# A change to a kernel

A Trainium2 kernel in raw Bass. Each change is traced through the code before it is run; then its result is given, and at the end why.

## The inputs

From the reference program:

~~~python
D_MODEL = 1024
BATCH = 1
SEQ = 512
DEPTH = 2
DEC_BATCH = 8
DEC_SEQ = 16
PAST_LEN = 1024
CHUNK = 64
N_MIXERS = 2
N_GLA_LAYERS = (DEPTH + 1) // 2
N_GDN_LAYERS = DEPTH // 2
DEEPNORM_ALPHA = (2.0 * DEPTH) ** 0.25
DEEPNORM_BETA = (8.0 * DEPTH) ** -0.25
LN_EPS = 1e-5
RMS_EPS = 1e-6
L2_EPS = 1e-6
FFN_RES = 0.5
GLA_HEADS = 4
GLA_DK = D_MODEL // 2 // GLA_HEADS
GLA_DV = D_MODEL // GLA_HEADS
GLA_GATE_RANK = 16
GLA_GATE_TAU = 16.0
GLA_QK_W = GLA_HEADS * GLA_DK
GLA_V_W = GLA_HEADS * GLA_DV
GLA_IN = 2 * GLA_QK_W + 2 * GLA_V_W
GDN_HEAD_DIM = 128
GDN_QK_HEADS = D_MODEL // GDN_HEAD_DIM
GDN_V_HEADS = 2 * GDN_QK_HEADS
GDN_KEY_W = GDN_QK_HEADS * GDN_HEAD_DIM
GDN_VAL_W = GDN_V_HEADS * GDN_HEAD_DIM
GDN_CONV = 4
GDN_CONV_DIM = 2 * GDN_KEY_W + GDN_VAL_W
GDN_IN = GDN_CONV_DIM + GDN_VAL_W + 2 * GDN_V_HEADS
D_FF = ((8 * D_MODEL // 3 + 127) // 128) * 128
kernel_name = 'hybrid_gla_gdn_macaron_stream_step'
~~~

The reference program's inputs, by name, type and shape:

~~~text
x_prompt: float32 [1, 512, 1024]
x_sample: float32 [8, 16, 1024]
state_gla: float32 [8, 1, 4, 128, 256]
state_gdn: float32 [8, 1, 16, 128, 128]
state_gdn_conv: float32 [8, 1, 3, 4096]
ln_g: float32 [2, 3, 1024]
ln_b: float32 [2, 3, 1024]
ffn1_w_gu: float32 [2, 1024, 5632]
ffn1_w_d: float32 [2, 2816, 1024]
ffn2_w_gu: float32 [2, 1024, 5632]
ffn2_w_d: float32 [2, 2816, 1024]
gla_w_in: float32 [1, 1024, 3072]
gla_w_a1: float32 [1, 1024, 16]
gla_w_a2: float32 [1, 16, 512]
gla_b_a: float32 [1, 512]
gla_norm_g: float32 [1, 256]
gla_w_o: float32 [1, 1024, 1024]
gdn_w_in: float32 [1, 1024, 6176]
gdn_conv_w: float32 [1, 4, 4096]
gdn_a_log: float32 [1, 16]
gdn_dt_bias: float32 [1, 16]
gdn_norm_g: float32 [1, 128]
gdn_w_o: float32 [1, 2048, 1024]
~~~

## The kernel

This version passes the check below. Parts that the changes do not touch are left out, as marked.

~~~python
from contextlib import ExitStack
import numpy as np
import concourse.bass as bass
from concourse import mybir
F32 = mybir.dt.float32
F32R = mybir.dt.float32r
U32 = mybir.dt.uint32
ALU = mybir.AluOpType
ACT = mybir.ActivationFunctionType
P = 128
D = 1024
KT = D // P
SEQ = 512
STREAMS, SLEN = 8, 16
TOK = SEQ + STREAMS * SLEN
TT = TOK // P
HALF = TOK // 2
PT = SEQ // P
# ... lines 19 to 24 left out
GLA_CHUNK = 64
NCK = SEQ // GLA_CHUNK
# ... lines 27 to 31 left out
HIST = CONV - 1
XPW = HIST + SEQ + STREAMS * (HIST + SLEN)
# ... lines 34 to 41 left out
CH_GLA = GLA_HEADS * 6 + KT
CH_GDN = 2 * (GDN_KH // 2 * 6 + KT)
N_CHUNKS = sum({"ffn": CH_FFN, "gla": CH_GLA, "gdn": CH_GDN}[kind] for kind, _ in PLAN)
C_ID, C_ONES, C_L128, C_L64, C_L16, C_NEG128, C_NEG16, C_BO16 = (P * i for i in range(8))
# ... lines 46 to 51 stand in the diff
    row, col = t[:, None], t[None, :]
    out = np.zeros((P, N_CONST), np.float32)
    out[:, C_ID:C_ID + P] = row == col
    out[:, C_ONES:C_ONES + P] = 1.0
    for at, n in ((C_L128, P), (C_L64, GLA_CHUNK), (C_L16, SLEN)):
        out[:, at:at + P] = (row <= col) & (row // n == col // n)
    out[:, C_NEG128:C_NEG128 + P] = np.where(out[:, C_L128:C_L128 + P] > 0, 0.0, NEG)
    out[:, C_NEG16:C_NEG16 + P] = np.where(out[:, C_L16:C_L16 + P] > 0, 0.0, NEG)
    out[:, C_BO16:C_BO16 + P] = row // SLEN == col // SLEN
    for lv in range(LEVELS):
        s = 2 ** lv
        lower = (row // (2 * s) == col // (2 * s)) & ((row // s) % 2 == 1) & ((col // s) % 2 == 0)
# ... lines 64 to 69 stand in the diff
    with ExitStack() as ctx:
        def sb(name, shape, dt=F32):
            return ctx.enter_context(nc.sbuf_tensor(name, shape, dt))
        x = sb("x", [P, KT, TOK])
# ... lines 74 to 80 left out
        cs = sb("cs", [P, N_CONST])
        lnc = sb("lnc", [P, DEPTH * 3, 2, KT])
        nrm = sb("nrm", [P, 4])
# ... lines 84 to 86 left out
        hist = sb("hist", [P, GDN_KH, 4 * STREAMS * HIST])
        newh = sb("newh", [P, GDN_KH, 4 * (STREAMS + 1) * HIST])
        work = sb("work", [P, 16384])
        gem = ctx.enter_context(nc.psum_tensor("gem", [P, 2, 2, 512], F32))
        msc = ctx.enter_context(nc.psum_tensor("msc", [P, 4, 512], F32))
        def view(at, *shape):
            n = int(np.prod(shape))
            v = work[:, at:at + n]
            if len(shape) == 1:
                return v
            names = "abcd"[:len(shape)]
            return v.rearrange(f"p ({' '.join(names)}) -> p {' '.join(names)}",
                               **{k: s for k, s in zip(names[1:], shape[1:])})
        def const(at, n=P):
            return cs[:, at:at + n]
        ident, ones = const(C_ID), const(C_ONES)
# ... lines 103 to 109 left out
            def at(self, step, j=0):
                return (number(step) * self.per + (j + 1 + self.before)) * self.by
# ... lines 112 to 134 left out
        def load_start(sp):
# ... lines 136 to 139 left out
            for dst, src in ((cs[:], consts), (lnc[:], ln_cols), (nrm[:], norm_cols)):
                sp.dma_start(dst, src).then_inc(inputs_loaded.sem, inputs_loaded.by)
        N_IN = 3
        def pe_tile(pe, T, par, kts, rh, rl, before=None):
# ... lines 144 to 269 left out
        def dve_down(dve, ph, b_down, scale, stats):
            def body(i):
                for par in range(2):
# ... lines 273 to 275 left out
                    dve.scalar_tensor_tensor(out=halves(xt), in0=halves(xt), scalar=scale, in1=slot(par),
                                             op0=ALU.mult, op1=ALU.add).then_inc(evacuated[par].sem, 1)
# ... lines 278 to 285 left out
                    else:
                        dve.wait_ge(sum_ready.sem, sum_ready.at(k - 1, 1))
                        dve.tensor_tensor(zsum, zsum, xt, ALU.add).then_inc(sum_ready.sem, sum_ready.by)
                        dve.wait_ge(sq_ready.sem, sq_ready.at(k))
                        dve.tensor_tensor(zsqs, zsqs, zsq, ALU.add).then_inc(sum_ready.sem, sum_ready.by)
# ... lines 291 to 331 left out
        def dve_ln(dve, ph):
# ... lines 333 to 342 left out
            dve.tensor_scalar(tmp5, tmp5, 0.0, eps, ALU.max, ALU.add).then_inc(stat_step.sem, stat_step.by)
# ... lines 344 to 385 left out
        pair = [flat[:, 0:TOK], flat[:, 2 * 512:2 * 512 + TOK]]
        def tiles5(ap):
            return ap.rearrange("p (t n) -> p t n", t=TT)
        def col(t, n=P):
            return slice(t * n, (t + 1) * n)
        def bc(ap, n):
            return ap.unsqueeze(2).broadcast_to([P, ap.shape[1], n])
# ... lines 393 to 396 left out
        def pe_tile_parts(pe, T, par, parts, need=None):
# ... lines 398 to 418 left out
        def pe_projection(pe, b_down, ready, last_step):
            def down(i):
                for par in range(2):
# ... lines 422 to 426 left out
                    pe_tile(pe, tile(b_down, 2, i, par), par, KT, hh, hl, before=need)
# ... lines 428 to 440 left out
        a_ket = view(12 * TOK, TT, P)
        a_att = view(13 * TOK, TT, P)
        a_vt = view(14 * TOK, TT, 2 * P)
        a_lah = view(16 * TOK, TT, P)
# ... lines 445 to 451 stand in the diff
        a_rank = view(10 * TOK, TOK)
        a_abs = view(8 * TOK, 2, 512)
        a_w1 = view(18 * TOK, KT, RANK)
        a_w2 = view(18 * TOK + 128, 512)
        a_b = view(18 * TOK + 640, 512)
        a_ss, a_std = small[:, 40:45], small[:, 48:53]
# ... lines 458 to 464 stand in the diff
        a_sst = Signal("gla_state_stored", per=2, by=16)
        GLA_ORDER = (4, 5, 0, 1, 2, 3)
        def gla_tile(i, j):
            return tile(base["gla", 0] + 4, 6, i, GLA_ORDER.index(j))
        def pe_gla(pe, occ):
# ... lines 470 to 482 left out
            for t in range(TT):
# ... lines 484 to 486 left out
                pe.matmul(bank, a_rank[0:RANK, col(t)], a_w2[0:RANK, :], start=True, stop=False)
# ... lines 488 to 491 left out
            def body(i, last=False):
                h = i
                def parts(a, b):
                    for n in range(a, b):
                        j = GLA_ORDER[n // KT]
                        if not (last and j < 4):
                            pe_tile_parts(pe, gla_tile(i, j), n // KT % 2, [n % KT])
# ... lines 499 to 520 left out
                for n in range(NCK):
# ... lines 522 to 528 left out
                    if n >= 2:
                        pe.wait_ge(gla["state"].sem, gla["state"].at(h, n - 2))
                    pe.matmul(msc[:, 2 + c, 0:2 * P], a_ket[rows, t, :], a_vt[rows, t, :],
                                     start=True, stop=True)\
                       .then_inc(gla["u_mm"].sem, gla["u_mm"].by)
                    if n == 0:
                        pe.wait_ge(gla["s_zero"].sem, gla["s_zero"].at(h))
                    else:
                        pe.wait_ge(gla["state"].sem, gla["state"].at(h, n - 1))
                    pe.matmul(msc[rows, t % 2, 0:2 * P], a_qd[:, n * GLA_CHUNK:(n + 1) * GLA_CHUNK], a_s,
                                     start=False, stop=True, skip_group_check=True)\
                       .then_inc(gla["o_mm"].sem, gla["o_mm"].by)
                    if n < 7:
                        parts(16 + 3 * n, 19 + 3 * n)
                pe.wait_ge(a_sld.sem, a_sld.at(h))
                pe.wait_ge(gla["state"].sem, gla["state"].at(h, NCK - 1))
                for d in range(2):
                    for s in range(STREAMS):
                        c0 = SEQ + s * SLEN
                        mm = pe.matmul(msc[:, 2, d * P + s * SLEN:d * P + (s + 1) * SLEN], a_sin[:, s, d, :],
                                       a_qd[:, c0:c0 + SLEN], start=True, stop=True)
                mm.then_inc(gla["qs_mm"].sem, gla["qs_mm"].by)
                parts(37, 40)
                pe.wait_ge(gla["o"].sem, gla["o"].at(h, PT - 2))
                pe.wait_ge(gla["qs"].sem, gla["qs"].at(h))
                pe.matmul(msc[:, 0, 0:2 * P], a_att[:, PT, :], a_vt[:, PT, :], start=True, stop=True,
                          skip_group_check=True)
                for d in range(2):
                    mm = pe.matmul(msc[:, 0, d * P:(d + 1) * P], a_f[:, d, :], ident, start=False, stop=True,
# ... lines 558 to 575 stand in the diff
                    for t in range(TT):
                        mm = pe.transpose(pair[d][:, col(t)], a_o[:, t, d * P:(d + 1) * P], ident)
                    mm.then_inc(gla["og_mm"].sem, gla["og_mm"].by)
            gla_loop(pe, body)
            pe_projection(pe, b + GLA_HEADS * 6, gla["split"], GLA_HEADS - 1)
        def v_tile(i, j):
            return tile(base["gla", 0], 6, i, j)
# ... lines 583 to 586 left out
        def act_gla(act, occ):
# ... lines 588 to 609 left out
            def body(i, last=False):
# ... lines 611 to 622 left out
                act.dma_start(a_sin.rearrange("p s d n -> p s (d n)"), gla_s[h]).then_inc(a_sld.sem, a_sld.by)
                act.wait_ge(gla["v_mm"].sem, gla["v_mm"].at(h, 0))
                act.copy(a_vt[:, :, 0:P], tiles5(pair[1])).then_inc(gla["v"].sem, gla["v"].by)
                act.wait_ge(gla["v_mm"].sem, gla["v_mm"].at(h, 1))
                act.copy(a_vt[:, :, P:2 * P], tiles5(pair[0])).then_inc(gla["v"].sem, gla["v"].by)
# ... lines 628 to 634 left out
                act.copy(a_ket, tiles5(pair[0])).then_inc(gla["ke"].sem, gla["ke"].by)
                tile_out(1)
                for n in range(NCK):
                    if n % 2:
                        act.wait_ge(gla["o_mm"].sem, gla["o_mm"].at(h, n))
# ... lines 640 to 642 left out
                act.wait_ge(gla["qs_mm"].sem, gla["qs_mm"].at(h))
                act.copy(a_f, msc[:, 2, 0:2 * P].rearrange("p (d n) -> p d n", d=2)).then_inc(gla["qs"].sem, gla["qs"].by)
                tile_out(4)
                act.wait_ge(gla["mid"].sem, gla["mid"].at(h))
                act.copy(a_o[:, PT, :], msc[:, 0, 0:2 * P]).then_inc(gla["o"].sem, gla["o"].by)
                for t in range(TT):
# ... lines 649 to 651 left out
                    ins = act.activation(a_sq, a_o[:, t, :], ACT.Square, accum_out=a_ss[:, t:t + 1])
                    ins.then_inc(gla["sq"].sem, 1)
# ... lines 654 to 656 left out
                act.wait_ge(gla["s_new"].sem, gla["s_new"].at(h, 1))
                act.dma_start(gla_s_out[h], a_sin.rearrange("p s d n -> p s (d n)")).then_inc(a_sst.sem, a_sst.by)
# ... lines 659 to 662 left out
        def dve_gla(dve, occ):
# ... lines 664 to 670 left out
            def body(i, last=False):
# ... lines 672 to 675 left out
                dve.tensor_copy(a_bs, pair[0]).then_inc(gla["bs"].sem, gla["bs"].by)
# ... lines 677 to 697 left out
                dve.memset(a_s, 0.0).then_inc(gla["s_zero"].sem, gla["s_zero"].by)
                dve.copy_predicated(a_att[:, 0:PT, :], over_tiles(const(C_L64), PT).bitcast(U32),
                                    tiles5(pair[1])[:, 0:PT, :])
                dve.copy_predicated(a_att[:, PT, :], const(C_L16).bitcast(U32), pair[1][:, SEQ:TOK])\
                   .then_inc(gla["att"].sem, gla["att"].by)
                for n in range(NCK):
                    dve.wait_ge(gla["u_mm"].sem, gla["u_mm"].at(h, n))
                    dve.wait_ge(gla["o_mm"].sem, gla["o_mm"].at(h, n))
                    end = (n + 1) * GLA_CHUNK - 1
                    if n == 0:
                        dve.wait_ge(gla["s_zero"].sem, gla["s_zero"].at(h))
                    else:
                        dve.wait_ge(gla["state"].sem, gla["state"].at(h, n - 1))
                    dve.scalar_tensor_tensor(out=a_s, in0=a_s, scalar=a_e[:, end:end + 1],
                                                    in1=msc[:, 2 + n % 2, 0:2 * P], op0=ALU.mult, op1=ALU.add)\
                       .then_inc(gla["state"].sem, gla["state"].by)
# ... lines 714 to 731 stand in the diff
                dve.wait_ge(gla["std"].sem, gla["std"].at(h))
                dve.reciprocal(a_std, a_std).then_inc(gla["rs"].sem, gla["rs"].by)
                dve.wait_ge(gla["rs"].sem, gla["rs"].at(h))
                dve.tensor_tensor(a_o, a_o, bc(a_std, 2 * P), ALU.mult).then_inc(gla["on"].sem, gla["on"].by)
                for d in range(2):
                    dve.wait_ge(gla["og_mm"].sem, gla["og_mm"].at(h, d))
                    dve.wait_ge(evacuated[d].sem, evacuated[d].at(half(gla_tile(i, 4 + d))))
                    if d:
                        dve.wait_ge(gla["split"].sem, gla["split"].at(h, 0))
                    dve.scalar_tensor_tensor(out=a_og, in0=pair[d], scalar=nrm[:, d:d + 1], in1=a_z[d],
                                                    op0=ALU.mult, op1=ALU.mult)\
                       .then_inc(gla["og"].sem, gla["og"].by)
# ... lines 744 to 747 left out
        def split_hidden(dve, src, slot_pair, d, step, S):
            to = slot_pair * 2 + d
            k = step * 2 + (d + (0 if S is gla else 2 * GLA_HEADS))
            dve.wait_ge(S["og"].sem, S["og"].at(step, d))
            dve.tensor_copy(hh[:, to, :], src).then_inc(split_hi.sem, 1)
            dve.wait_ge(split_hi.sem, k + 1)
            dve.tensor_tensor(hl[:, to, :], src, hh[:, to, :].bitcast(F32), ALU.subtract)\
               .then_inc(S["split"].sem, S["split"].by)
        NU = 2 * TT
        d_in = [view(j * TOK, TOK) for j in range(4)]
        d_xp, d_acc = view(4 * TOK, XPW), view(4 * TOK + XPW, XPW)
        AT = 4 * TOK + 2 * XPW
        d_qk = view(AT + TOK, TOK)
        d_qt = view(AT, TT, P)
        d_z = [view(AT, TOK), d_qk]
        AT += 2 * TOK
        d_kq = view(AT, 2, TOK)
        AT += 2 * TOK
        d_kt = view(AT, TT, P)
        AT += TOK
        d_vt = view(AT, 2, TT, P)
        AT += 2 * TOK
        d_at = view(AT, NU, P)
        AT += NU * P
        d_og = [view(AT - NU * P, TOK), view(AT - NU * P + TOK, TOK)]
        d_U = view(AT, NU, P)
        AT += NU * P
        d_dt = view(AT, NU, P)
        d_o = view(AT, TT, 2, P)
# ... lines 777 to 783 stand in the diff
        d_s = view(AT, 2, P)
        assert AT + 2 * P <= 16384
        d_sqs = small[:, 64:64 + P]
# ... lines 787 to 790 left out
        d_egs = gq[:, at2:at2 + STREAMS * GDN_VH].rearrange("p (s h) -> p s h", s=STREAMS)
        at2 += STREAMS * GDN_VH
        d_hq = gq[:, at2:at2 + NQ * TT * 2].rearrange("p (a t h) -> p a t h", a=NQ, t=TT)
        at2 += NQ * TT * 2
        d_hegs = gq[:, at2:at2 + STREAMS * 2].rearrange("p (s h) -> p s h", s=STREAMS)
        at2 += STREAMS * 2
        d_ss, d_rs = gq[:, at2:at2 + NU], gq[:, at2 + NU:at2 + 2 * NU]
        d_os, d_ors = gq[:, at2 + 2 * NU:at2 + 3 * NU], gq[:, at2 + 3 * NU:at2 + 4 * NU]
        at2 += 4 * NU
# ... lines 800 to 807 left out
            return d_hq[:, GN.index(name), t, v:v + 1]
        gdn = {n: Signal("gdn_" + n, per=p) for n, p in dict(
            ab_mm=1, gates=7, gact=5, cum_mm=1, cact=3, copied=1, zero=1, cum=1, neg=1, conv_h=1,
# ... lines 811 to 821 stand in the diff
        hist_stored = Signal("hist_stored", by=16)
        Z_PARTS = 4 * KT
        LEVEL_PARTS = {1: (18, 19), 2: (19, 24), 3: (24, 26), 4: (26, 26), 5: (26, 30), 6: (30, 32)}
        SEQ_PARTS = ((32, 33, 34, 35), (35, 35, 36, 37), (37, 37, 38, 39), (39, 39, 40, 40))
        CHAINS = ((slice(0, 4), 0, LEVELS), (slice(4, 8), 2, LEVELS), (slice(8, 10), 0, STREAM_LEVELS))
# ... lines 827 to 830 left out
        def unit(v, t):
            return 4 * v + t if t < PT else 8 + v
# ... lines 833 to 838 left out
        for lv, c, us, bank, n in chain_items():
# ... lines 840 to 845 left out
        def pe_gdn(pe, occ):
# ... lines 847 to 853 left out
            for t in range(TT):
                for k in range(KT):
                    mm = pe.matmul(msc[:, 0, t * 32:(t + 1) * 32], x[:, k, col(t)], d_wab[:, k, :],
# ... lines 857 to 860 left out
            for t in range(TT):
                pe.matmul(msc[:, 1, t * 16:(t + 1) * 16], const(C_L128 if t < PT else C_L16), d_gq[:, 0, t, :],
                          start=True, stop=True)
            for t in range(TT):
                pe.matmul(msc[:, 2, t * 16:(t + 1) * 16], ones if t < PT else const(C_BO16), d_gq[:, 0, t, :],
                          start=True, stop=True)
            for s in range(STREAMS):
                mm = pe.matmul(msc[:, 3, s * 16:(s + 1) * 16],
                               cs[:, C_M8 + s:C_M8 + s + 1].broadcast_to([P, P]), d_gq[:, 0, PT, :],
# ... lines 870 to 874 left out
            def body(hf, i, last=False):
                s = i + 4 * hf
                def parts(a, b):
                    for n in range(Z_PARTS if last else 0, 6 * KT):
# ... lines 879 to 885 stand in the diff
                pe.wait_ge(conv_act.sem, conv_act.at(s * 4 + 1))
                transposes(pe, pair[1], d_in[1], gdn["qk_mm"])
                parts(1, 8)
                for j, free in ((0, gdn["qt"]), (1, gdn["kt"])):
                    pe.wait_ge(conv_act.sem, conv_act.at(s * 4 + 2 + j))
                    pe.wait_ge(free.sem, free.at(s))
                    transposes(pe, pair[j], d_in[2 + j], gdn["v_mm"])
                parts(8, 9)
                pe.wait_ge(gdn["v"].sem, gdn["v"].at(s, 0))
                transposes(pe, pair[0], d_qt.rearrange("p t n -> p (t n)"), gdn["kq_mm"])
                pe.wait_ge(gdn["v"].sem, gdn["v"].at(s, 1))
                transposes(pe, pair[1], d_kt.rearrange("p t n -> p (t n)"), gdn["kq_mm"])
                parts(9, 11)
                pe.wait_ge(gdn["kq"].sem, gdn["kq"].at(s, 1))
                for out, j, signal in ((0, 0, gdn["kk_mm"]), (1, 1, gdn["qkm_mm"])):
                    for t in range(TT):
                        mm = pe.matmul(pair[out][:, col(t)], d_kq[:, 0, col(t)], d_kq[:, j, col(t)],
                                       start=True, stop=True)
                    mm.then_inc(signal.sem, signal.by)
                parts(11, 12)
                pe.wait_ge(gdn["hq"].sem, gdn["hq"].at(s))
                for v, free, j in ((0, gdn["kk"], 1), (1, gdn["qkm"], 0)):
                    pe.wait_ge(free.sem, free.at(s, j))
                    for t in range(TT):
                        tri, neg = (C_L128, C_NEG128) if t < PT else (C_L16, C_NEG16)
# ... lines 911 to 925 left out
                for lv in range(1, LEVELS):
                    def product_p(c):
# ... lines 928 to 932 left out
                        before = [(lv - 1, c)] + {0: [(lv - 1, 2)] if lv > 1 else [], 1: [], 2: [(lv, 0)]}[c]
                        pe.wait_ge(gdn["u"].sem, gdn["u"].at(s, max(ML[k] for k in before if k in ML)))
# ... lines 935 to 972 left out
                ks, qs, tw, o = (msc[:, j, 0:2 * P] for j in range(4))
                for t in range(PT):
                    if t == 0:
                        pe.wait_ge(gdn["s_zero"].sem, gdn["s_zero"].at(s))
                        pe.wait_ge(gdn["u"].sem, gdn["u"].at(s, ML[LEVELS - 1, 1]))
                    else:
                        pe.wait_ge(gdn["state"].sem, gdn["state"].at(s, t - 1))
# ... lines 980 to 1004 left out
                    parts(b, c)
                    pe.wait_ge(gdn["vn"].sem, gdn["vn"].at(s, t))
                    pe.wait_ge(gdn["att"].sem, gdn["att"].at(s, 1))
                    if t == PT - 1:
                        pe.wait_ge(gdn["w"].sem, gdn["w"].at(s, PT))
                    for v in range(2):
                        mm = pe.matmul(o[:, col(v)], d_at[:, unit(v, t), :], d_vn[:, v, :], start=True, stop=True)
                    mm.then_inc(gdn["o_mm"].sem, gdn["o_mm"].by)
                    pe.wait_ge(gdn["ke"].sem, gdn["ke"].at(s, t))
                    for v in range(2):
                        mm = pe.matmul(ks[:, col(v)], d_ke[:, v, :], d_vn[:, v, :], start=True, stop=True)
                    mm.then_inc(gdn["su_mm"].sem, gdn["su_mm"].by)
                    parts(c, d)
                pe.wait_ge(gdn["a"].sem, gdn["a"].at(s, PT))
                for v in range(2):
                    mm = pe.matmul(tw[:, col(v)], d_U[:, unit(v, PT), :], d_ws[:, v, :], start=True, stop=True)
                mm.then_inc(gdn["tw_mm"].sem, gdn["tw_mm"].by)
                parts(40, 41)
                pe.wait_ge(gdn["vn"].sem, gdn["vn"].at(s, PT))
                pe.wait_ge(gdn["o"].sem, gdn["o"].at(s, PT - 1))
                for v in range(2):
                    mm = pe.matmul(o[:, col(v)], d_at[:, unit(v, PT), :], d_vn[:, v, :], start=True, stop=True)
                mm.then_inc(gdn["o_mm"].sem, gdn["o_mm"].by)
# ... lines 1028 to 1053 stand in the diff
        def proj_start(hf):
            return base["gdn", 0] + (4 + 4 * 6 if hf == 0 else CH_GDN - KT)
        def gdn_loop(eng, hf, body):
            n = GDN_KH // 2 - hf
# ... lines 1058 to 1061 left out
        def act_gdn(act, occ):
            b = base["gdn", 0]
            def conv_in(T, par, tilenum, first):
# ... lines 1065 to 1069 left out
                act.copy(d_xp[:, XS0:XPW].rearrange("p (s n) -> p s n", s=STREAMS)[:, :, HIST:],
                                gem[:, par, 1, SEQ - HALF:HALF].rearrange("p (s n) -> p s n", s=STREAMS))\
# ... lines 1072 to 1104 left out
            def body(hf, i, last=False):
# ... lines 1106 to 1110 left out
                def tile_out(j):
# ... lines 1112 to 1118 left out
                    act.activation(halves(d_z[j - 4]), slot(j % 2), ACT.Silu).then_inc(evacuated[j % 2].sem, evacuated[j % 2].by)
                    act_split(act, T, j % 2)
                for j in range(2):
                    act.wait_ge(gdn["qk_mm"].sem, gdn["qk_mm"].at(s, j))
                    for t in range(TT):
# ... lines 1124 to 1126 left out
                        ins = act.activation(d_sqs, pair[j][:, col(t)], ACT.Square, accum_out=d_ss[:, k:k + 1])
                        ins.then_inc(gdn["sq"].sem, gdn["sq"].by)
# ... lines 1129 to 1131 left out
                for j in range(2):
                    act.wait_ge(gdn["v_mm"].sem, gdn["v_mm"].at(s, j))
                    act.copy(d_vt[:, j], tiles5(pair[j])).then_inc(gdn["v"].sem, gdn["v"].by)
                for j in range(2):
                    act.wait_ge(gdn["kq_mm"].sem, gdn["kq_mm"].at(s, j))
                    act.copy(d_kq[:, 1 - j, :], pair[j]).then_inc(gdn["kq"].sem, gdn["kq"].by)
                act.wait_ge(gdn["qkm_mm"].sem, gdn["qkm_mm"].at(s))
                act.copy(d_qk, pair[1]).then_inc(gdn["qkm"].sem, gdn["qkm"].by)
                for v in range(2):
                    act.wait_ge(gdn["dt_mm"].sem, gdn["dt_mm"].at(s, v))
                    for t in range(TT):
                        ins = act.activation(d_dt[:, unit(v, t), :], pair[v][:, col(t)], ACT.Exp,
                                             bias=num("ngc", t, v))
                    ins.then_inc(gdn["dt"].sem, gdn["dt"].by)
# ... lines 1146 to 1159 left out
                act.dma_start(d_sin, gdn_s[s]).then_inc(d_sld.sem, d_sld.by)
                tile_out(3)
                def squares(t):
                    for v in range(2):
                        k = 2 * t + v
                        act.wait_ge(gdn["o"].sem, gdn["o"].at(s, t))
                        if k:
                            act.wait_ge(gdn["osq"].sem, gdn["osq"].at(s, k - 1))
                        act.activation(d_sqs, d_o[:, t, v, :], ACT.Square, accum_out=d_os[:, k:k + 1])\
                           .then_inc(gdn["osq"].sem, gdn["osq"].by)
                def from_state(t):
                    act.wait_ge(gdn["ks_mm"].sem, gdn["ks_mm"].at(s, t))
                    for v in range(2):
                        src = msc[:, 1, col(v)] if t < PT else msc[:, 2, col(2 + v)]
                        ins = act.activation(d_o[:, t, v, :], src, ACT.Copy, scale=num("eg", t, v))
                    ins.then_inc(gdn["a"].sem, gdn["a"].by)
                def new_values(t):
                    act.wait_ge(gdn["tw_mm"].sem, gdn["tw_mm"].at(s, t))
                    for v in range(2):
                        ins = act.activation(d_vn[:, v, :], msc[:, 2, col(v)], ACT.Copy, scale=num("beta", t, v))
                    ins.then_inc(gdn["vn"].sem, gdn["vn"].by)
# ... lines 1181 to 1197 left out
                act.wait_ge(gdn["oss"].sem, gdn["oss"].at(s))
                act.activation(d_ors, d_os, ACT.Sqrt).then_inc(gdn["ostd"].sem, gdn["ostd"].by)
                tile_out(4)
                tile_out(5)
                act.wait_ge(gdn["s_new"].sem, gdn["s_new"].at(s, 1))
                act.dma_start(gdn_s_out[s], d_sin).then_inc(d_sst.sem, d_sst.by)
# ... lines 1204 to 1207 left out
        def dve_gdn(dve, occ):
            b = base["gdn", 0]
            def conv(T, par, tilenum, head, j, first=False, taps=range(CONV)):
# ... lines 1211 to 1218 left out
                for r in taps:
                    tap = convw[:, head, j * CONV + r:j * CONV + r + 1]
                    src = d_xp[:, r:r + XPW - HIST]
                    dst = d_acc[:, 0:XPW - HIST]
                    if r == 0:
                        ins = dve.tensor_scalar(dst, src, tap, None, ALU.mult)
                    else:
                        dve.wait_ge(conv_step.sem, conv_step.at(tilenum, r - 1))
                        ins = dve.scalar_tensor_tensor(out=dst, in0=src, scalar=tap, in1=dst, op0=ALU.mult,
                                                       op1=ALU.add)
                    ins.then_inc(conv_step.sem, conv_step.by)
# ... lines 1230 to 1233 left out
                dve.tensor_copy(new[:, 1:, :], seg[:, :, SLEN:SLEN + HIST]).then_inc(conv_done.sem, conv_done.by)
# ... lines 1235 to 1241 left out
            dve.tensor_tensor(d_y, ab[:, :, 0:GDN_VH], dtb, ALU.add).then_inc(gdn["gates"].sem, gdn["gates"].by)
            dve.tensor_copy(d_gq[:, 1], ab[:, :, GDN_VH:]).then_inc(gdn["gates"].sem, gdn["gates"].by)
            dve.wait_ge(gdn["gact"].sem, gdn["gact"].at(0, 2))
            dve.scalar_tensor_tensor(out=d_y, in0=d_y, scalar=0.0, in1=d_l, op0=ALU.max, op1=ALU.add)\
# ... lines 1246 to 1248 left out
            dve.tensor_tensor(d_y, d_y, d_adt[:, 0, :].unsqueeze(1).broadcast_to([P, TT, GDN_VH]), ALU.mult)\
# ... lines 1250 to 1253 left out
            dve.tensor_scalar(d_gq[:, 1], d_gq[:, 1], 1.0, None, ALU.add).then_inc(gdn["gates"].sem, gdn["gates"].by)
# ... lines 1255 to 1263 left out
            dve.wait_ge(gdn["cum"].sem, gdn["cum"].at(0))
            dve.tensor_tensor(d_gq[:, 3], d_glast, cum, ALU.subtract).then_inc(gdn["copied"].sem, gdn["copied"].by)
            dve.wait_ge(gdn["cact"].sem, gdn["cact"].at(0, 2))
# ... lines 1267 to 1273 stand in the diff
                s = i + 4 * hf
                def convolve(j, taps=range(CONV)):
                    if not last:
# ... lines 1277 to 1281 left out
                dve.wait_ge(gdn["sq"].sem, gdn["sq"].at(s, NU - 1))
                dve.tensor_scalar(d_ss, d_ss, L2_EPS, None, ALU.add).then_inc(gdn["ss"].sem, gdn["ss"].by)
# ... lines 1284 to 1289 left out
                dve.tensor_tensor(d_qt, tiles5(pair[0]), bc(d_rs[:, 0:TT], P), ALU.mult).then_inc(gdn["qt"].sem, gdn["qt"].by)
                dve.tensor_tensor(d_kt, tiles5(pair[1]), bc(d_rs[:, TT:NU], P), ALU.mult).then_inc(gdn["kt"].sem, gdn["kt"].by)
# ... lines 1292 to 1295 left out
                for v in range(2):
                    pu, su = slice(4 * v, 4 * v + 4), 8 + v
# ... lines 1298 to 1362 left out
                dve.memset(d_s, 0.0).then_inc(gdn["s_zero"].sem, gdn["s_zero"].by)
                def key_ends(t):
                    dve.wait_ge(gdn["kt"].sem, gdn["kt"].at(s))
                    if t:
                        dve.wait_ge(gdn["su_mm"].sem, gdn["su_mm"].at(s, t - 1))
                    for v in range(2):
                        ins = dve.tensor_scalar(d_ke[:, v, :], d_kt[:, t, :], num("ke", t, v), None, ALU.mult)
                    ins.then_inc(gdn["ke"].sem, gdn["ke"].by)
                def less_old(t):
                    dve.wait_ge(gdn["ks_mm"].sem, gdn["ks_mm"].at(s, t))
                    for v in range(2):
                        out, src = (d_w, msc[:, 0, col(v)]) if t < PT else (d_ws, msc[:, 3, col(v)])
                        ins = dve.scalar_tensor_tensor(out=out[:, v, :], in0=src, scalar=num("neg_eg", t, v),
                                                       in1=d_vt[:, v, t, :], op0=ALU.mult, op1=ALU.add)
                    ins.then_inc(gdn["w"].sem, gdn["w"].by)
                def outputs(t):
                    dve.wait_ge(gdn["o_mm"].sem, gdn["o_mm"].at(s, t))
                    dve.wait_ge(gdn["a"].sem, gdn["a"].at(s, t))
                    dve.tensor_tensor(d_o[:, t], d_o[:, t],
                                      msc[:, 3, 0:2 * P].rearrange("p (v n) -> p v n", v=2), ALU.add)\
                       .then_inc(gdn["o"].sem, gdn["o"].by)
                def decay_stream(v):
# ... lines 1385 to 1404 stand in the diff
                for t in range(PT):
                    key_ends(t)
                    less_old(t)
# ... lines 1408 to 1413 left out
                    if t == 3:
                        less_old(PT)
                    outputs(t)
                    dve.wait_ge(gdn["su_mm"].sem, gdn["su_mm"].at(s, t))
                    if t == 0:
                        dve.wait_ge(gdn["s_zero"].sem, gdn["s_zero"].at(s))
                    else:
                        dve.wait_ge(gdn["state"].sem, gdn["state"].at(s, t - 1))
                    for v in range(2):
                        ins = dve.scalar_tensor_tensor(out=d_s[:, v, :], in0=d_s[:, v, :],
                                                       scalar=num("egl", t, v), in1=msc[:, 0, col(v)],
                                                       op0=ALU.mult, op1=ALU.add)
                    ins.then_inc(gdn["state"].sem, gdn["state"].by)
# ... lines 1427 to 1433 stand in the diff
                dve.wait_ge(gdn["ostd"].sem, gdn["ostd"].at(s))
                dve.reciprocal(d_ors, d_ors).then_inc(gdn["ors"].sem, gdn["ors"].by)
                dve.wait_ge(gdn["ors"].sem, gdn["ors"].at(s))
# ... lines 1437 to 1445 stand in the diff
                dve_down(dve, ("gdn", 0), proj_start(hf), ALPHA if hf == 0 else 1.0, stats=hf == 1)
        PE_OF = {"ffn": pe_ffn, "gla": pe_gla, "gdn": pe_gdn}
        ACT_OF = {"ffn": act_ffn, "gla": act_gla, "gdn": act_gdn}
# ... lines 1449 to 1452 left out
        def _(sp):
            load_start(sp)
            for dst, src in ((a_w1, w_a1), (a_w2[0:RANK, :], w_a2), (a_b[0:1, :], b_a)):
                sp.dma_start(dst, src).then_inc(a_param.sem, a_param.by)
            for dst, src in ((d_wab, w_ab), (d_adt, a_dt.broadcast_to([P, 2, GDN_VH])),
                             (convw[:], conv_w), (hist[:], hist_in)):
                sp.dma_start(dst, src).then_inc(d_param.sem, d_param.by)
# ... lines 1460 to 1509 left out
    def put(w, row, col, rows=D):
# ... lines 1511 to 1550 left out
def kernel(**ins):
    import concourse.bacc as _bacc
    from concourse.bass_utils import run_bass_kernel_spmd as _run
    ins = {k: np.asarray(v) for k, v in ins.items()}
# ... lines 1555 to 1598 left out
~~~

## The check

Each version is built for the chip and then run in the instruction-level simulator with its race detector on. The run must end, and the outputs must be finite and agree with the reference within bounds. A version can fail by a data race, a semaphore race, a deadlock, NaN or inf, wrong values, a read of memory that it has not written, or a refusal by the build. The simulator fills memory that was never written with NaN and refuses most reads of bytes that still belong to an earlier tile.

## Change 1, to the kernel above

~~~diff
--- before.py
+++ after.py
@@ -46,6 +46,9 @@
 C_MASK = 8 * P
 C_M8 = C_MASK + LEVELS * P
 C_MEAN = C_M8 + STREAMS
+C_PAR = C_MEAN + 2
+ROWS = 32
+NROW = P // ROWS
 N_CONST = C_MEAN + 8
 def constants():
     t = np.arange(P)
@@ -64,6 +67,8 @@
         out[:, C_MASK + lv * P:C_MASK + (lv + 1) * P] = lower if lv else lower.T
     out[:, C_M8:C_M8 + STREAMS] = row // SLEN == np.arange(STREAMS)[None, :]
     out[:, C_MEAN] = 1.0 / D
+    for r in range(2):
+        out[:, C_PAR + r] = t // SLEN % 2 == r
     return out
 def build(nc, wstream, x_in, consts, ln_cols, w_a1, w_a2, b_a, norm_cols, w_ab, a_dt, conv_w, hist_in,
           gla_s, gdn_s, y_out, gla_p_out, gdn_p_out, hist_out, gla_s_out, gdn_s_out):
@@ -445,7 +450,7 @@
         a_o = view(16 * TOK, TT, 2 * P)
         a_sin = view(18 * TOK, STREAMS, 2, P)
         a_s = view(18 * TOK + 2048, 2 * P)
-        a_vx = view(8 * TOK, STREAMS, P)
+        a_vx = view(8 * TOK, 2, 2 * P)
         a_f = view(8 * TOK, 2, P)
         a_sq = view(8 * TOK + 1024, 2 * P)
         a_la = view(18 * TOK + 2304, TT, 512)
@@ -458,7 +463,7 @@
         gla = {n: Signal("gla_" + n, per=p) for n, p in dict(
             rank_mm=1, rank=1, logit_mm=TT, logit_act=3 * TT, la=TT, zeroed=1,
             lah=1, bc_mm=1, bs=1, v_mm=2, v=2, exp=2, kdiff=1, kexp=1, dec=3, ke_mm=1, ke=1, att_mm=1, att=1,
-            s_zero=1, u_mm=NCK, o_mm=NCK, state=NCK, o=TT, qs_mm=1, qs=1, vx=2, su_mm=2, s_dec=2, s_new=2,
+            s_zero=1, u_mm=NCK, o_mm=NCK, state=NCK, o=TT, qs_mm=1, qs=1, vx=1, su_mm=1, s_dec=1, s_new=2,
             sq=1, ss=1, std=1, rs=1, on=1, og_mm=2, og=2, split=2, mid=1).items()}
         a_param = Signal("gla_params_loaded", by=16)
         a_sld = Signal("gla_state_loaded", by=16)
@@ -558,18 +563,14 @@
                                    skip_group_check=True)
                 mm.then_inc(gla["mid"].sem, gla["mid"].by)
                 parts(40, 43)
-                for d in range(2):
-                    pe.wait_ge(gla["vx"].sem, gla["vx"].at(h, d))
-                    if d == 1:
-                        pe.wait_ge(gla["s_new"].sem, gla["s_new"].at(h, 0))
-                    for g in range(2):
-                        mm = pe.matmul(msc[:, 2 + g, :], a_ket[:, PT, :],
-                                       a_vx[:, 4 * g:4 * g + 4, :].rearrange("p s n -> p (s n)"),
-                                       start=True, stop=True)
-                    mm.then_inc(gla["su_mm"].sem, gla["su_mm"].by)
-                    if d == 0:
-                        parts(43, 46)
-                parts(46, 48)
+                pe.wait_ge(gla["o"].sem, gla["o"].at(h, PT))
+                pe.wait_ge(gla["vx"].sem, gla["vx"].at(h))
+                for j in range(NROW):
+                    two = slice(ROWS * j, ROWS * (j + 1))
+                    mm = pe.matmul(msc[:, j, :], a_ket[two, PT, :],
+                                   a_vx[two, :, :].rearrange("p r n -> p (r n)"), start=True, stop=True)
+                mm.then_inc(gla["su_mm"].sem, gla["su_mm"].by)
+                parts(43, 48)
                 pe.wait_ge(gla["on"].sem, gla["on"].at(h))
                 pe.wait_ge(gla["s_new"].sem, gla["s_new"].at(h, 1))
                 for d in range(2):
@@ -714,18 +715,18 @@
                 dve.wait_ge(gla["qs_mm"].sem, gla["qs_mm"].at(h))
                 dve.wait_ge(gla["mid"].sem, gla["mid"].at(h))
                 ends = a_e[:, SEQ:TOK].rearrange("p (s n) -> p s n", n=SLEN)[:, :, SLEN - 1:SLEN]\
-                    .broadcast_to([P, STREAMS, P])
-                for d in range(2):
-                    if d:
-                        dve.wait_ge(gla["su_mm"].sem, gla["su_mm"].at(h, 0))
-                    v = a_vt[:, PT, d * P:(d + 1) * P].unsqueeze(1).broadcast_to([P, STREAMS, P])
-                    m = bc(cs[:, C_M8:C_M8 + STREAMS], P)
-                    dve.tensor_tensor(a_vx, v, m, ALU.mult).then_inc(gla["vx"].sem, gla["vx"].by)
-                    dve.tensor_tensor(a_sin[:, :, d, :], a_sin[:, :, d, :], ends, ALU.mult).then_inc(gla["s_dec"].sem, gla["s_dec"].by)
-                    dve.wait_ge(gla["su_mm"].sem, gla["su_mm"].at(h, d))
-                    dve.wait_ge(gla["s_dec"].sem, gla["s_dec"].at(h, d))
-                    dve.tensor_tensor(a_sin[:, :, d, :], a_sin[:, :, d, :],
-                                             msc[:, 2:4, :].rearrange("p b (s n) -> p (b s) n", n=P), ALU.add)\
+                    .broadcast_to([P, STREAMS, 2 * P])
+                v = a_vt[:, PT, :]
+                for r in range(2):
+                    ins = dve.tensor_scalar(a_vx[:, r, :], v, cs[:, C_PAR + r:C_PAR + r + 1], None, ALU.mult)
+                ins.then_inc(gla["vx"].sem, gla["vx"].by)
+                every = a_sin.rearrange("p s d n -> p s (d n)")
+                dve.tensor_tensor(every, every, ends, ALU.mult).then_inc(gla["s_dec"].sem, gla["s_dec"].by)
+                dve.wait_ge(gla["su_mm"].sem, gla["su_mm"].at(h))
+                dve.wait_ge(gla["s_dec"].sem, gla["s_dec"].at(h))
+                for g in range(2):
+                    dve.tensor_tensor(every[:, 4 * g:4 * g + 4, :], every[:, 4 * g:4 * g + 4, :],
+                                      msc[:, 2 * g:2 * g + 2, :].rearrange("p b (r n) -> p (b r) n", r=2), ALU.add)\
                        .then_inc(gla["s_new"].sem, gla["s_new"].by)
                 dve.wait_ge(gla["sq"].sem, (h + 1) * TT)
                 dve.tensor_scalar(a_ss, a_ss, 1.0 / (2 * P), RMS_EPS, ALU.mult, ALU.add).then_inc(gla["ss"].sem, gla["ss"].by)
@@ -777,7 +778,7 @@
         AT += NU * P
         d_T, d_P, d_M = view(AT, NU, P), view(AT + NU * P, NU, P), view(AT + 2 * NU * P, NU, P)
         d_sin = view(AT, 2, STREAMS, P)
-        d_vx = view(AT + 2048, STREAMS, P)
+        d_vx = view(AT + 2048, 2, 2, P)
         d_f, d_ws = view(AT + 2048, 2, 2, P), view(AT + 2048 + 4 * P, 2, P)
         d_w, d_vn, d_ke = (view(AT + 3072 + j * 2 * P, 2, P) for j in range(3))
         AT += 3 * NU * P
@@ -811,11 +812,11 @@
             hq=1, qk_mm=2, sq=NU, ss=1, std=1, rs=2, qt=1, kt=1, v_mm=2, v=2, kq_mm=2, kq=2, kk_mm=1, kk=2, qkm_mm=1,
             qkm=1, dt_mm=2, dt=2, att=2, m=2, ml=3, tr_mm=3, p_mm=18, p=18, x_mm=15, y_mm=18, t0=3, t=15, u=21,
             s_zero=1, ks_mm=TT, f_mm=2, f=2, w=TT, a=TT, ke=TT, tw_mm=TT, vn=TT, o_mm=TT, o=TT, su_mm=PT, state=PT,
-            vx=2, ssu_mm=2, s_dec=2, s_new=2, osq=NU, oss=1, ostd=1, ors=1, on=1, og_mm=2, og=2, split=2).items()}
+            vx=1, ssu_mm=2, s_dec=2, s_new=2, osq=NU, oss=1, ostd=1, ors=1, on=1, og_mm=2, og=2, split=2).items()}
         d_param = Signal("gdn_params_loaded", by=16)
         d_sld = Signal("gdn_state_loaded", by=16)
         d_sst = Signal("gdn_state_stored", per=2, by=16, before=1)
-        gdn["s_new"].before = gdn["og"].before = 1
+        gdn["og"].before = 2
         conv_step = Signal("conv_step", per=4)
         conv_done = Signal("conv_done")
         conv_act = Signal("conv_silu_done")
@@ -879,7 +880,7 @@
                         if a <= n < b:
                             pe_tile_parts(pe, gdn_tile(hf, i, n // KT, last), n // KT % 2, [n % KT])
                 parts(0, 1)
-                pe.wait_ge(gdn["s_new"].sem, gdn["s_new"].at(s - 1, 1))
+                pe.wait_ge(gdn["og"].sem, gdn["og"].at(s - 1, 0))
                 pe.wait_ge(conv_act.sem, conv_act.at(s * 4))
                 transposes(pe, pair[0], d_in[0], gdn["qk_mm"])
                 pe.wait_ge(gdn["og"].sem, gdn["og"].at(s - 1, 1))
@@ -1028,26 +1029,21 @@
                 parts(41, 43)
                 pe.wait_ge(gdn["ke"].sem, gdn["ke"].at(s, PT))
                 pe.wait_ge(gdn["state"].sem, gdn["state"].at(s, PT - 1))
-                def stream_update(v):
-                    pe.wait_ge(gdn["vx"].sem, gdn["vx"].at(s, v))
-                    for g in range(2):
-                        mm = pe.matmul(msc[:, g, :], d_ke[:, v, :],
-                                       d_vx[:, 4 * g:4 * g + 4, :].rearrange("p s n -> p (s n)"),
-                                       start=True, stop=True)
+                pe.wait_ge(gdn["o"].sem, gdn["o"].at(s, PT))
+                pe.wait_ge(gdn["vx"].sem, gdn["vx"].at(s))
+                for v in range(2):
+                    for j in range(NROW):
+                        two = slice(ROWS * j, ROWS * (j + 1))
+                        mm = pe.matmul(msc[:, j, 2 * P * v:2 * P * (v + 1)], d_ke[two, v, :],
+                                       d_vx[two, v, :, :].rearrange("p r n -> p (r n)"), start=True, stop=True)
                     mm.then_inc(gdn["ssu_mm"].sem, gdn["ssu_mm"].by)
-                def turn_outputs(v):
+                parts(43, 48)
+                pe.wait_ge(gdn["on"].sem, gdn["on"].at(s))
+                pe.wait_ge(gdn["s_new"].sem, gdn["s_new"].at(s, 1))
+                for v in range(2):
                     for t in range(TT):
-                        mm = pe.transpose(pair[1][:, col(t)], d_o[:, t, v, :], ident)
+                        mm = pe.transpose(pair[v][:, col(t)], d_o[:, t, v, :], ident)
                     mm.then_inc(gdn["og_mm"].sem, gdn["og_mm"].by)
-                stream_update(0)
-                parts(43, 46)
-                pe.wait_ge(gdn["on"].sem, gdn["on"].at(s))
-                turn_outputs(0)
-                parts(46, 48)
-                pe.wait_ge(gdn["s_new"].sem, gdn["s_new"].at(s, 0))
-                stream_update(1)
-                pe.wait_ge(gdn["og"].sem, gdn["og"].at(s, 0))
-                turn_outputs(1)
             for hf in range(2):
                 gdn_loop(pe, hf, body)
                 pe_projection(pe, proj_start(hf), gdn["split"], 4 * hf + 3)
@@ -1267,7 +1263,7 @@
             dve.tensor_scalar(d_gq[:, 5], d_gq[:, 2], -1.0, None, ALU.mult).then_inc(gdn["neg"].sem, gdn["neg"].by)
             dve.wait_ge(gdn["neg"].sem, gdn["neg"].at(0))
             conv(b + 3, 1, 3, 0, 3)
-            dve.memset(d_os, 0.0).then_inc(gdn["s_new"].sem, gdn["s_new"].by)
+            dve.memset(d_os, 0.0).then_inc(gdn["og"].sem, gdn["og"].by)
             dve.memset(d_ors, 0.0).then_inc(gdn["og"].sem, gdn["og"].by)
             dve.memset(d_rs, 0.0).then_inc(d_sst.sem, d_sst.by)
             def body(hf, i, last=False):
@@ -1385,20 +1381,21 @@
                     dve.wait_ge(gdn["f_mm"].sem, gdn["f_mm"].at(s, v))
                     dve.tensor_tensor(d_sin[:, v], d_sin[:, v], bc(d_hegs[:, :, v], P), ALU.mult)\
                        .then_inc(gdn["s_dec"].sem, gdn["s_dec"].by)
-                def spread_values(v):
-                    src = d_vn[:, v, :].unsqueeze(1).broadcast_to([P, STREAMS, P])
-                    dve.tensor_tensor(d_vx, src, bc(cs[:, C_M8:C_M8 + STREAMS], P), ALU.mult)\
-                       .then_inc(gdn["vx"].sem, gdn["vx"].by)
+                def spread_values():
+                    for r in range(2):
+                        ins = dve.tensor_scalar(d_vx[:, :, r, :], d_vn, cs[:, C_PAR + r:C_PAR + r + 1], None,
+                                                ALU.mult)
+                    ins.then_inc(gdn["vx"].sem, gdn["vx"].by)
                 def new_stream(v):
                     dve.wait_ge(gdn["ssu_mm"].sem, gdn["ssu_mm"].at(s, v))
                     dve.wait_ge(gdn["s_dec"].sem, gdn["s_dec"].at(s, v))
-                    dve.tensor_tensor(d_sin[:, v], d_sin[:, v],
-                                      msc[:, 0:2, :].rearrange("p b (s n) -> p (b s) n", n=P), ALU.add)\
+                    pairs = d_sin[:, v].rearrange("p (j r) n -> p j (r n)", r=2)
+                    dve.tensor_tensor(pairs, pairs, msc[:, :, 2 * P * v:2 * P * (v + 1)], ALU.add)\
                        .then_inc(gdn["s_new"].sem, gdn["s_new"].by)
                 def gate_outputs(v):
                     dve.wait_ge(gdn["og_mm"].sem, gdn["og_mm"].at(s, v))
                     dve.wait_ge(evacuated[v].sem, evacuated[v].at(half(gdn_tile(hf, i, 4 + v, last))))
-                    dve.scalar_tensor_tensor(out=d_og[v], in0=pair[1], scalar=nrm[:, 2:3], in1=d_z[v],
+                    dve.scalar_tensor_tensor(out=d_og[v], in0=pair[v], scalar=nrm[:, 2:3], in1=d_z[v],
                                              op0=ALU.mult, op1=ALU.mult)\
                        .then_inc(gdn["og"].sem, gdn["og"].by)
                     split_hidden(dve, d_og[v], i, v, s, gdn)
@@ -1427,7 +1424,7 @@
                 key_ends(PT)
                 decay_stream(1)
                 dve.wait_ge(gdn["vn"].sem, gdn["vn"].at(s, PT))
-                spread_values(0)
+                spread_values()
                 outputs(PT)
                 dve.wait_ge(gdn["osq"].sem, gdn["osq"].at(s, NU - 1))
                 dve.tensor_scalar(d_os, d_os, 1.0 / P, RMS_EPS, ALU.mult, ALU.add).then_inc(gdn["oss"].sem, gdn["oss"].by)
@@ -1437,9 +1434,8 @@
                 flat_o = d_o.rearrange("p t v n -> p (t v) n")
                 dve.tensor_tensor(flat_o, flat_o, bc(d_ors, P), ALU.mult).then_inc(gdn["on"].sem, gdn["on"].by)
                 new_stream(0)
-                spread_values(1)
+                new_stream(1)
                 gate_outputs(0)
-                new_stream(1)
                 gate_outputs(1)
             for hf in range(2):
                 gdn_loop(dve, hf, body)
~~~

### Trace

1. The diff, hunk by hunk.
   - Constants: `C_PAR = C_MEAN + 2`, `ROWS = 32`, `NROW = 4`; two parity columns filled in `constants()`.
   - GLA views and signals: `a_vx` becomes [2, 256]; `vx`, `su_mm`, `s_dec` become one per head.
   - PE GLA: four matmuls with K=32, one into each `msc` bank 0..3; new wait on `o` at PT; `parts(43, 48)` merged.
   - DVE GLA: two parity multiplies, one decay, two adds (`s_new` twice).
   - GDN views and signals: `d_vx` [2, 2, 128], `vx=1`, `s_new.before` gone, `og.before = 2`.
   - PE GDN head: the wait on `s_new` becomes `og.at(s - 1, 0)`.
   - PE GDN tail: eight matmuls with K=32 into banks 0..3, column half `v`; both output transposes move after `s_new`, into `pair[v]`.
   - DVE GDN: the `d_os` memset signals `og`; one `spread_values()`; `new_stream(v)` reads column half `v` of all four banks; gates read `pair[v]`.

2. Constants. `C_PAR + 1` is `C_MEAN + 3`, below `N_CONST = C_MEAN + 8`. Only `C_MEAN` was filled there before. Row p of column r is 1 when `p // 16 % 2 == r`. Rows 32j..32j+31 hold streams 2j and 2j+1, so the parity selects exactly one of them. The columns arrive with the `consts` load. Right.

3. GLA shapes. `a_vx[two, :, :]` flattens to 512 columns and `a_ket[two, PT, :]` has 128: the output is [128, 512], one full 2 KiB bank. For j=0 the operands start at partition 0, for j=3 at 96. The Trainium skill (TensorE: Matmul & The Clock Gate) allows row tiles to start at 0/32/64/96. Its PSUM page forbids different row tiles in one bank at once; here bank j belongs to row tile j alone. Bank j columns `r*256 + (d n)` are stream 2j+r. For g=1, `every[:, 4:8, :]` meets banks 2..3 as (b r) = 4 by 256. The indices agree.

4. GLA bank reuse. Are the old readers of banks 0..3 finished? Banks 0 and 1 feed the `a_o` copies on ACT; `o.at(h, PT)` = 5h+5 is signalled by the last of these. Bank 2 was read by ACT for `a_f`, signalled by `qs`, already waited on. Banks 2 and 3 were read by the state updates, covered by `state.at(h, NCK - 1)`. All closed. Reads of the new result follow `su_mm.at(h)` = h+1, signalled by the last of four in-order matmuls, and PE leaves these banks alone until `s_new.at(h, 1)` = 2h+2.

5. GLA SBUF. `a_vx` covers 512 words from 8*TOK and overlaps `a_f`; `dve.wait_ge(gla["mid"]...)` follows PE's last read of `a_f`. `a_sq` starts 1024 words on. `a_sin` is read by PE before `qs_mm`, which DVE waits for before the decay. The two adds touch separate streams, both after `s_dec`. Closed.

6. GLA progress. PE now needs `o` at PT before `su_mm`. ACT signals it after `tile_out(4)` and `mid`; tile 4 ends at part 39, issued in `parts(37, 40)` before `mid`. DVE gives `vx` without needing `su_mm`. Parts 43..47 precede PE's wait on `on`, so a later output of tile 5 is not starved. No cycle appears.

7. GDN startup counts. `og` with `before=2`: at s=0, `at(-1, 0)` = 1 and `at(-1, 1)` = 2, supplied by the `d_os` and `d_ors` memsets in DVE order. At s=1 the values are 3 and 4, supplied by the two gates of s=0. For s=7 the waits are 15 and 16. `s_new.at(s, 1)` = 2s+2 matches two increments per step. The `d_os` memset is still ordered before the accumulators through PE's first transpose. Closed.

8. GDN buffers. `d_vx` covers AT+2048..AT+2559, aliasing `d_f` but no longer `d_ws` at AT+2560. `spread_values()` follows `vn` at PT, which follows `tw_mm` at PT, which PE issues after waiting on `a` at PT. `d_vn` at AT+3328 is separate. Shapes: `d_vx[:, :, r, :]` and `d_vn` are both [128, 2, 128]. The matmul operand `d_vx[two, v]` is [32, 256]. `pairs` is [128, 4, 256], matching `msc[:, :, 256v:256(v+1)]`. Values are right.

9. GDN banks before the update. Bank 0's state read is covered by `state`, bank 1 and the upper half of bank 2 by `a` at PT, the lower half of bank 2 by `vn` at PT, bank 3 by `o` at PT. The old contents are done with.

10. GDN banks during the update. PE issues for v=0: banks 0,1,2,3, columns 0..255, then `mm.then_inc(gdn["ssu_mm"]...)`; straight afterwards for v=1: banks 0,1,2,3, columns 256..511. No wait stands between the two groups. DVE's `new_stream(0)` waits only `ssu_mm.at(s, 0)` = 2s+1 and `s_dec`, then reads columns 0..255 of all four banks. At s=0 the value 1 releases it while the four matmuls of v=1 may still be writing those banks. The previous code had `pe.wait_ge(gdn["s_new"]..., 0)` before `stream_update(1)`; that wait is gone.

11. Does another chain order them? DVE before `new_stream(0)` waits on `osq` and `ostd`. ACT gives these after `o` at PT and `oss`; neither comes from PE after the v=1 group. ACT's `tile_out(4)` and `tile_out(5)` come after the Sqrt. PE signals nothing that DVE awaits between the groups and `new_stream(0)`; `og_mm` and `ssu_mm.at(s, 1)` = 2s+2 are awaited later. The accesses stay unordered.

12. Are separate columns enough? By the Trainium skill (PSUM — Partial Sum Buffer), TensorE writing and VectorE reading one bank and quadrant at once raise a collision even at disjoint columns; guarding must be by bank × quadrant. Both accesses span all 128 partitions. In likely timing DVE first passes through squares, a square root, a reciprocal and a 1280-column multiply, so actual overlap is not certain; the missing order is.

13. The rest of GDN. PE's transposes wait for `s_new.at(s, 1)`, so they do not collide with the adds. `pair[0]` lies at flat columns 0..639 and `pair[1]` at 1024..1663, in separate banks, so gate 0 may read while transpose 1 writes. PE issues parts 43..47 before waiting on `on`, so the ACT tile outputs are fed. No deadlock.

14. Weighing: arithmetic, counts and SBUF lifetimes close. The one open place is step 10, present in every GDN step: PE's second-half writes against DVE's first-half read in four shared banks with no ordering semaphore. The bytes are disjoint, so a detector that looked only at bytes or at actual overlap could let it through. The forecast is a PSUM bank conflict, with a pass as the alternative.

Verdict before the run: it fails with a data race (chance of passing: 42 in 100).

### Result

The version failed with a data race.

~~~text
PsumBankConflict: PSUM bank conflict (core 0): DVE READ(msc) and the earlier PE WRITE(msc) both use PSUM bank 4, partitions 0-31, and nothing orders them: the earlier instruction is PE instruction #12225 and engine DVE is only synchronized with PE instructions through #12224.
Prior Instruction I-10327 :  PE Matmult out=[dt.float32@msc_set+256:[[2048, 128], [1, 256]]] in=[dt.float32@work_set+14518:[[16384, 32], [1, 256]], dt.float32@work_set+15926:[[16384, 32], [1, 128]]] start_tensor_calc=True stop_tensor_calc=True tile_size=(32, 128) tile_position=(0, 0) 
Current Instruction I-4425 : DVE TensorTensor wait:S[gdn_s_dec]>=R[DVE_tmp_3904] out=[dt.float32@work_set+12214:[[16384, 128], [1, 1024]]] in=[dt.float32@work_set+12214:[[16384, 128], [1, 1024]], dt.float32@msc_set:[[2048, 128], [512, 4], [1, 256]]] op=AluOpType.add  update:S[gdn_s_new]++1
~~~

## Trying a fix

Step 10 found it: PE #12225, writing msc+256 in bank 4, is the v=1, j=0 matmul; DVE I-4425 is `new_stream(0)`, ordered only through #12224. Its `ssu_mm` wait must count both groups; waiting on DVE keeps PE's eight matmuls together.

~~~diff
--- before.py
+++ after.py
@@ -1388,5 +1388,5 @@
                     ins.then_inc(gdn["vx"].sem, gdn["vx"].by)
                 def new_stream(v):
-                    dve.wait_ge(gdn["ssu_mm"].sem, gdn["ssu_mm"].at(s, v))
+                    dve.wait_ge(gdn["ssu_mm"].sem, gdn["ssu_mm"].at(s, 1))
                     dve.wait_ge(gdn["s_dec"].sem, gdn["s_dec"].at(s, v))
                     pairs = d_sin[:, v].rearrange("p (j r) n -> p j (r n)", r=2)
~~~

Both adds now wait for 2s+2, signalled by the last v=1 matmul, so every PE write to the four banks precedes either read. PE needs nothing from `new_stream(0)` to reach that increment, so no cycle arises, and its transposes still wait for both `s_new` increments. The counts are unchanged. The remaining risk is a later fault, in the moved gates or the startup counts, that the early stop hid; a pass is more likely. Chance of passing: 90 in 100.

The patched version passed the check.

The run confirms that the later wait closes the conflict and that no further fault stood behind it, though the version was not run on a chip. The patch cures the fault; it gives up letting the first add overlap PE's second group, which the bank rule does not allow here. "Its `ssu_mm` wait must count both groups" is too strong: a PE wait for `gdn["s_new"].at(s, 0)` before the `v=1` group, as before the change, would also order them.

## Why change 1 failed

The deciding rule, from the Trainium skill's page on PSUM and the message, is order by bank and quadrant, even for disjoint columns. Before the change `stream_update(1)` came after PE's wait for `s_new.at(s, 0)`, so PE could not reuse the banks early.

On a chip a simultaneous access raises `PSUM_COLLISION` and may corrupt the read. Whether the two meet in time is not run; DVE has other work first, so harm is unclear.

The trace in hindsight. The forecast was right, by the true cause. Step 10 decided it, with step 11 finding no other chain and step 12 applying the bank rule. Recounted, these hold: the `og` waits 1 and 2 at s=0 and 15 and 16 at s=7, and `d_vx` from AT+2048 to AT+2559.

Step 6 rested on the left-out `tile_out` of GLA: with `GLA_ORDER`, part 39 belongs to order position 4, and the printed lines do not show which numbering `tile_out(4)` uses. Step 13 rested on the left-out definition of `flat`.

The result settles step 14's doubt: the detector objects to disjoint columns of one bank.

To carry over. When two matmul groups write different columns of the same PSUM banks and another engine reads the first group's columns, check that in each shared bank and quadrant the second group's writes are ordered either before that read or after it. Separate columns are not enough.
